# A change to a kernel

A Trainium2 kernel in Tile. Each change is traced through the code before it is run; then its result is given, and at the end why.

## The inputs

From the reference program:

~~~python
D_MODEL = 1024
BATCH = 1
SEQ = 256
DEPTH = 2
N_A_LAYERS = DEPTH // 2
N_B_LAYERS = DEPTH - N_A_LAYERS
A_CHUNK = 128
A_GROUPS = 8
A_WIDTH = 2 * D_MODEL
A_GROUP_DIM = A_WIDTH // A_GROUPS
B_HEADS = 16
B_HEAD_DIM = D_MODEL // B_HEADS
B_BLOCK = 256
B_TOPK = 3
B_QCHUNK = 32
N_EXPERTS = 64
TOP_K = 8
N_GROUPS = 8
TOPK_GROUPS = 4
EXPERT_DIM = 256
SHARED_DIM = 256
ROUTED_SCALE = 2.5
MOE_ROW_BLOCK = 128
RMS_EPS = 1e-6
LN_EPS = 1e-5
NEG_INF = -1e30
kernel_name = 'hybrid_gmlp_moba_moe_yoco'
_drawn_inputs = setup_inputs
def setup_inputs(seed: int = 0) -> dict:
    key = jax.random.key(seed)
    ks = jax.random.split(key, 32)
    f32 = jnp.float32
    def nrm(k, shape, s):
        return jax.random.normal(k, shape, f32) * s
    D = D_MODEL
    return {
        'x': nrm(ks[0], (BATCH, SEQ, D), 1.0),
        'c': nrm(ks[1], (BATCH, D), 1.0),
        'ada_w': nrm(ks[2], (DEPTH, D, 6 * D), 0.2 * D ** -0.5),
        'ada_b': nrm(ks[3], (DEPTH, 6 * D), 0.02),
        'norm_mix': 1.0 + nrm(ks[4], (DEPTH, D), 0.02),
        'norm_ffn': 1.0 + nrm(ks[5], (DEPTH, D), 0.02),
        'a_w_in': nrm(ks[6], (N_A_LAYERS, D, 2 * A_WIDTH), D ** -0.5),
        'a_b_in': nrm(ks[7], (N_A_LAYERS, 2 * A_WIDTH), 0.02),
        'a_ln_g': 1.0 + nrm(ks[8], (N_A_LAYERS, A_WIDTH), 0.02),
        'a_ln_b': nrm(ks[9], (N_A_LAYERS, A_WIDTH), 0.02),
        'a_w_s': nrm(ks[10], (N_A_LAYERS, A_GROUPS, A_CHUNK, A_CHUNK), 0.5 * A_CHUNK ** -0.5),
        'a_b_s': 1.0 + nrm(ks[11], (N_A_LAYERS, A_GROUPS, A_CHUNK), 0.02),
        'a_w_out': nrm(ks[12], (N_A_LAYERS, A_WIDTH, D), A_WIDTH ** -0.5),
        'kv_norm': 1.0 + nrm(ks[13], (D,), 0.02),
        'kv_ada_w': nrm(ks[14], (D, 2 * D), 0.2 * D ** -0.5),
        'kv_ada_b': nrm(ks[15], (2 * D,), 0.02),
        'kv_w_k': nrm(ks[16], (D, D), D ** -0.5),
        'kv_w_v': nrm(ks[17], (D, D), D ** -0.5),
        'b_w_q': nrm(ks[18], (N_B_LAYERS, D, D), D ** -0.5),
        'b_w_o': nrm(ks[19], (N_B_LAYERS, D, D), D ** -0.5),
        'moe_router': nrm(ks[20], (DEPTH, D, N_EXPERTS), D ** -0.5),
        'moe_bias': nrm(ks[21], (DEPTH, N_EXPERTS), 0.01),
        'moe_w_gate': nrm(ks[22], (DEPTH, N_EXPERTS, D, EXPERT_DIM), D ** -0.5),
        'moe_w_up': nrm(ks[23], (DEPTH, N_EXPERTS, D, EXPERT_DIM), D ** -0.5),
        'moe_w_down': nrm(ks[24], (DEPTH, N_EXPERTS, EXPERT_DIM, D), EXPERT_DIM ** -0.5),
        'sh_w_gate': nrm(ks[25], (DEPTH, D, SHARED_DIM), D ** -0.5),
        'sh_w_up': nrm(ks[26], (DEPTH, D, SHARED_DIM), D ** -0.5),
        'sh_w_down': nrm(ks[27], (DEPTH, SHARED_DIM, D), SHARED_DIM ** -0.5),
        'final_norm': 1.0 + nrm(ks[28], (D,), 0.02),
    }
def setup_inputs(seed=0):
    import zlib
    import numpy as np
    out = dict(_drawn_inputs(seed))
    spreads = {}
    factors = {'norm_mix': 8.0,
     'norm_ffn': 3.374,
     'a_b_in': 8.0,
     'a_ln_g': 8.0,
     'a_ln_b': 8.0,
     'a_b_s': 8.0,
     'kv_norm': 8.0,
     'kv_ada_w': 3.145,
     'kv_ada_b': 8.0,
     'final_norm': 2.739}
    for name, (base, spread) in spreads.items():
        noise = np.random.default_rng([zlib.crc32(name.encode()), seed]).standard_normal(out[name].shape)
        drawn = base * np.exp(spread * noise) if base else spread * noise
        out[name] = __import__('jax').numpy.asarray(drawn.astype(out[name].dtype))
    for name, factor in factors.items():
        out[name] = (out[name] * factor).astype(out[name].dtype)
    return out
~~~

## The kernel

This version passes the check below. Parts that the changes do not touch are left out, as marked.

~~~python
from contextlib import ExitStack, nullcontext
import concourse.bass as bass
import concourse.tile as tile
from concourse import mybir
from concourse.bass import ds
from concourse._compat import with_exitstack
F32 = mybir.dt.float32
F32R = mybir.dt.float32r
BF16 = mybir.dt.bfloat16
I32 = mybir.dt.int32
AF = mybir.ActivationFunctionType
ALU = mybir.AluOpType
AX = mybir.AxisListType
P = 128
D = 1024
KT = 8
NE = 64
NJ = 96
RMS_EPS = 1e-6
# ... lines 20 to 25 stand in the diff
    n = NE - s0
    dyn = [160, 128, 128, 128] + [96] * 7 + [64] * 18
    dyn += [32] * (n - len(dyn))
    caps += dyn[:n]
    odd = [k for k in range(s0, NE) if caps[k] % 64]
    items = [[k] for k in range(s0, NE) if caps[k] % 64 == 0]
    first = [list(range(a, min(a + 2, s0))) for a in range(0, s0, 2)]
    for p in first:
        if len(p) == 1 and caps[p[0]] % 64:
# ... lines 35 to 38 left out
    items.sort(key=cost)
# ... lines 40 to 50 left out
    for k in seq:
        c = caps[k]
        base = 0
# ... lines 54 to 64 left out
    for blk in blocks:
        if len(blk) == 1:
            k, base, _ = blk[0]
            units += [(k, base), (k, base + 32)]
        else:
            for s in blk:
                units.append((s[0], s[1]) if s else (NE + 1, 0))
    while len(units) % 8:
# ... lines 73 to 78 stand in the diff
    import numpy as np
    cols = []
    at = 0
    def add(name, a):
        nonlocal at
        a = np.broadcast_to(np.asarray(a, np.float32), (P, np.shape(a)[-1]))
        _TAB[name] = (at, a.shape[1])
        at += a.shape[1]
        cols.append(a)
    p = np.arange(P)[:, None]
    add("iota", np.arange(P)[None, :])
# ... lines 90 to 96 stand in the diff
        ub = np.array([u[1] for u in units])
        nb = len(units) // 2
        s = np.arange(P) % 64
        idx = np.stack([ub[2 * b + s // 32] + s % 32 + 1 for b in range(nb)], axis=1)
        add(f"idx{l}", idx)
        e = np.arange(NE)
        key = np.where(e < STATIC[l], (NE - e) * 32768, NE - 1 - e)
        add(f"key{l}", key[None, :])
        add(f"kcol{l}", np.concatenate([key, key])[:, None])
        add(f"caps{l}", np.array(caps)[None, :])
# ... lines 107 to 114 left out
def tile_model(ctx: ExitStack, tc: tile.TileContext, A: dict, out: bass.AP):
    nc = tc.nc
    V, S, G, T = nc.vector, nc.scalar, nc.gpsimd, nc.tensor
    cst = ctx.enter_context(tc.tile_pool(name="cst", bufs=1))
    wp = ctx.enter_context(tc.tile_pool(name="wp", bufs=1))
    big = ctx.enter_context(tc.tile_pool(name="big", bufs=5))
    sb = ctx.enter_context(tc.tile_pool(name="sb", bufs=1))
    ps = ctx.enter_context(tc.tile_pool(name="ps", bufs=4, space=bass.MemoryType.PSUM))
    uid = [0]
    def nm(s):
        uid[0] += 1
        return f"{s}_{uid[0]}"
    def b8(shape=(P, KT, 256), dt=F32):
        return big.tile(list(shape), dt, tag="b8", name=nm("b8"))
    def s2(shape, dt=F32):
        return sb.tile(list(shape), dt, tag="s2", name=nm("s2"), bufs=6)
    def h1(shape, dt=F32):
        return sb.tile(list(shape), dt, tag="h1", name=nm("h1"), bufs=5)
    def sm(shape, dt=F32, tag="sm", bufs=5):
        return sb.tile(list(shape), dt, tag=tag, name=nm(tag), bufs=bufs)
    def g4(shape, dt=F32):
        return sb.tile(list(shape), dt, tag="g4", name=nm("g4"), bufs=2)
    def wk(shape=(P, 512), dt=F32):
        return ps.tile(list(shape), dt, tag="wk", name=nm("wk"), bufs=4)
    def accs():
        return [ps.tile([P, 512], F32, tag="acc", name=nm("acc"), bufs=4) for _ in range(4)]
    issued = []
    def after(back=1):
        return tc.issue_after(issued[-back]) if len(issued) >= back else nullcontext()
    def load_w(src, n=6144, xa=None, xb=None):
        wa = wb = None
        with after():
            if n >= 4096:
                wa = (xa or wp).tile([P, 4096], F32, tag="wa", name=nm("wa"), bufs=2 if xa else 3)
                ins = nc.sync.dma_start(wa, src[:, 0:4096])
            if n % 4096:
                wb = (xb or wp).tile([P, 2048], F32, tag="wb", name=nm("wb"), bufs=1 if xb else 3)
                ins = nc.sync.dma_start(wb, src[:, n - 2048:n])
        issued.append(ins.ins)
        return wa, wb
    def load_cols(src, i, n, k=KT):
        wa, wb = load_w(src[:, i * 6144:i * 6144 + n], n)
        if wa is not None:
            wa = wa.rearrange("p (k n) -> p k n", k=k)
        if wb is not None:
# ... lines 160 to 176 stand in the diff
    tab = cst.tile([P, NTAB], F32, name="tab")
    def tb(name, rows=P):
        a, n = _TAB[name]
        return tab[0:rows, a:a + n]
# ... lines 181 to 184 left out
    G.memset(onesf, 1.0)
    ident = cst.tile([P, P], F32, name="ident")
# ... lines 187 to 189 left out
    onesb = cst.tile([P, P], BF16, name="onesb")
# ... lines 191 to 194 left out
    G.affine_select(tri, onesb, [[1, P]], ALU.is_ge, 0.0, base=0, channel_multiplier=-1)
# ... lines 196 to 200 left out
    G.iota(pidxb, [[0, 1]], base=0, channel_multiplier=1, allow_small_or_imprecise_dtypes=True)
    cs = cst.tile([P, KT], F32, name="cs")
    S.activation(cs, pkc("c"), AF.Silu)
    def ada_block(wsrc, biasT, i, dstT, nt=3, gate=None, quiet=False):
        wa, wb = load_w(wsrc, 6144 if nt == 3 else 4096)
        wav = wa.rearrange("p (k n) -> p k n", k=KT)
        sa = s2((P, 512))
        if not quiet:
            V.tensor_scalar(wav[:, 0, :], wav[:, 0, :], cs[:, 0:1], None, ALU.mult)
            for k in range(1, KT):
                V.scalar_tensor_tensor(sa if k == KT - 1 else wav[:, 0, :], wav[:, k, :], cs[:, k:k + 1],
                                       wav[:, 0, :], ALU.mult, ALU.add)
        sb_ = None
        sums = [(wav, sa)] if quiet else []
        if wb is not None:
# ... lines 216 to 226 stand in the diff
        def part(c, n):
            return sa[:, c:c + n] if c < 512 else sb_[:, c - 512:c - 512 + n]
        def finish():
            n = 2 * min([nt] + list(gate or {}))
            for a, b in ((0, min(4, n)), (4, n)):
                if a >= b:
                    continue
                pt = wk((P, b - a))
                for q in range(a, b):
                    T.matmul(pt[:, q - a:q - a + 1], part(q * P, P), onesf[:, 0:1], start=True, stop=True)
                V.tensor_tensor(dstT[:, 6 * i + a:6 * i + b], pt, biasT[:, 6 * i + a:6 * i + b], ALU.add)
            for j, (r, dst) in (gate or {}).items():
                pg = wk((P, 256))
# ... lines 240 to 244 left out
    adaT = [cst.tile([P, 32], F32, name=f"adaT{l}") for l in range(2)]
    kvT = cst.tile([P, 16], F32, name="kvT")
    g1 = [None, None]
    g2 = [None, None]
    def ada(l, i, quiet=False):
        gate = {}
        for j in range(3):
            n = 3 * i + j - 16
            if n == 0:
                g1[l] = g4((P, D))
            if n == 4:
                g2[l] = g4((P, D))
            if n >= 0:
                gate[j] = (8 * l + n, (g1 if n < 4 else g2)[l][:, 256 * (n % 4):256 * (n % 4) + 256])
        return ada_block(A["wada"][l, i], pkc(f"adab{l}"), i, adaT[l], 3, gate, quiet)
    def kvada(i, quiet=False):
        n = 768 if i < 2 else 512
        return ada_block(A["wkva"][:, i * 6144:i * 6144 + n * 8], pkc("kvab"), i, kvT, n // 256, None, quiet)
    def scale_of(sc, norm, name):
# ... lines 264 to 290 stand in the diff
                    T.transpose(pt[:, cc, tt * P:(tt + 1) * P], rt[:, tt, c * P:(c + 1) * P], ident)
                o.append(pt[:, cc, :])
        return o
    def feature_major(rt, a, b):
        o = b8()
        for c, pt in enumerate(transposed(rt)):
            if c % 2 == 0:
                V.tensor_scalar(o[:, c, :], pt, a[:, c:c + 1], b[:, c:c + 1], ALU.mult, ALU.add)
# ... lines 299 to 306 stand in the diff
                t = h1((P, 256))
                V.scalar_tensor_tensor(t, pt, a[:, c:c + 1], hi[:, c, :], ALU.mult, ALU.subtract)
                V.tensor_scalar(lo[:, c, :], t, b[:, c:c + 1], None, ALU.add)
    def project_T(w, src, ep, pool):
        for q in range(w.shape[2] // P):
            h = halves(w[:, :, q * P:(q + 1) * P], pool)
            pu = wk((P, 256))
            for k in range(KT):
                mm3(pu, [h[:, 0, k, :], h[:, 1, k, :]], [src[0][:, k, :], src[1][:, k, :]], k == 0, k == KT - 1)
            ep(q, pu)
    def project(w, src, ep, pool, banks=None):
        for q in range(w.shape[2] // 256):
            pv = [wk((P, 256)) for _ in range(2)]
            for kh in range(2):
                h = halves(w[:, 4 * kh:4 * kh + 4, q * 256:(q + 1) * 256], pool)
                for tt in range(2):
                    for k in range(4):
                        kk = 4 * kh + k
                        c = slice(tt * P, (tt + 1) * P)
                        mm3(pv[tt], [src[0][:, kk, c], src[1][:, kk, c]], [h[:, 0, k, :], h[:, 1, k, :]], kk == 0, kk == KT - 1)
            for tt in range(2):
                ep(q, tt, pv[tt])
    def residual(x, acc, g):
        tmp = []
        for q in range(4):
            tmp.append(s2((P, 512)))
            hs = slice(512 * (q % 2), 512 * (q % 2) + 512)
            V.tensor_tensor(tmp[q], acc[q], g[:, hs], ALU.mult)
# ... lines 335 to 341 stand in the diff
        NU = len(units)
        nblk = len(blocks)
        sc2 = scale_of(adaT[l][:, 24:32], pkc(f"nffn{l}"), f"sc2_{l}")
        sh2 = adaT[l][:, 16:24]
        rw = s2((P, KT, NE))
# ... lines 347 to 353 stand in the diff
            for k in range(KT):
                T.matmul(pl[:, tt, :], hT[:, k, tt * P:(tt + 1) * P], rw[:, k, :], start=(k == 0), stop=(k == KT - 1))
# ... lines 356 to 363 stand in the diff
        ch = om([P, 2, NE])
        V.tensor_tensor(ch, sc, eb.unsqueeze(1).to_broadcast([P, 2, NE]), ALU.add)
        mx = om([P, 2, NE])
        for tt in range(2):
# ... lines 368 to 371 left out
        V.tensor_tensor(gs, mxv[:, :, :, 0], mxv[:, :, :, 1], ALU.add)
        gm = om([P, 2, 8], tag="t2", bufs=6)
        gr = om([P, 2, 8], tag="t2", bufs=6)
        for tt in range(2):
            V.max(gm[:, tt, :], gs[:, tt, :])
        V.memset(gm[:, :, 4:8], -3.0e38)
        for tt in range(2):
# ... lines 379 to 385 left out
        for tt in range(2):
            V.max(t8[:, tt, :], cm[:, tt, :])
        for tt in range(2):
# ... lines 389 to 391 left out
        pc = wk((P, 2, NE))
        T.matmul(pc[:, 0, :], tri, sel[:, 0, :], start=True, stop=True)
        T.matmul(pc[:, 1, :], tri, sel[:, 1, :], start=True, stop=False)
        T.matmul(pc[:, 1, :], onesb, sel[:, 0, :], start=False, stop=True)
        pn = wk((NE, NE + 2))
        for tt in range(2):
            T.matmul(pn[:, 0:NE], c64b, sel[:, tt, :], start=(tt == 0), stop=(tt == 1))
        for tt in range(2):
            T.matmul(pn[:, NE:NE + 1], sel[:, tt, :], c64b[:, 0:1], start=(tt == 0), stop=(tt == 1))
# ... lines 401 to 409 stand in the diff
        jk = om([NE, NE])
        V.tensor_scalar(jk, keyr, keyc, 0.0, ALU.is_gt, ALU.add, accum_out=rank)
        pr = om([NE, NE], BF16, tag="pr", bufs=1)
        V.tensor_scalar(pr, tb("iota", NE)[:, 0:NE], rank, None, ALU.is_equal)
        po = wk((1, NE))
        T.matmul(po, pidxb, pr, start=True, stop=True)
        order = om([1, NE], I32, tag="order", bufs=1)
        V.tensor_copy(order, po)
        pst = wk((NE, 256))
        for tt in range(2):
            T.matmul(pst[:, tt * P:(tt + 1) * P], slot[:, tt, :], identb, start=True, stop=True)
# ... lines 421 to 434 stand in the diff
            V.scalar_tensor_tensor(wsel[:, tt, :], cr[:, tt, :], -2.5e38, sc[:, tt, :], ALU.is_lt, ALU.mult,
                                   accum_out=wsum[:, tt:tt + 1])
        wrec = om([P, 2], tag="t1", bufs=8)
        V.reciprocal(wrec, wsum)
        for tt in range(2):
            V.tensor_scalar(wsel[:, tt, :], wsel[:, tt, :], wrec[:, tt:tt + 1], 2.5, ALU.mult, ALU.mult)
        pgt = wk((NE, 256))
        for tt in range(2):
            T.transpose(pgt[:, tt * P:(tt + 1) * P], wsel[:, tt, :], ident)
        GT = om([NE, 256], tag="GT", bufs=1)
        S.copy(GT, pgt)
        pgu = wk((P, 2, NU))
        for tt in range(2):
            T.matmul(pgu[:, tt, :], GT[:, tt * P:(tt + 1) * P], puf, start=True, stop=True)
        gu = om([P, 2, NU, 2], F32R, tag="gu", bufs=1)
        V.tensor_copy(gu[:, :, :, 0], pgu)
# ... lines 451 to 457 stand in the diff
        jk3 = om([NE, 4], tag="t2", bufs=6)
        V.tensor_scalar(jk3, tb("m64", NE), exc, 0.0, ALU.is_lt, ALU.add, accum_out=ovf)
        ovb = om([NE, 1], BF16, tag="ovb", bufs=1)
        V.tensor_copy(ovb, ovf)
        pv = wk((NE, 2))
        T.matmul(pv[:, 0:1], tris, ovb, start=True, stop=True)
        T.matmul(pv[:, 1:2], onesb[0:NE, 0:NE], ovb, start=True, stop=True)
        ost = om([NE, 2], tag="t1", bufs=8)
        V.tensor_copy(ost, pv)
        ints = om([1, NJ + 1], I32, tag="ints", bufs=1)
        V.tensor_copy(ints[:, NJ:NJ + 1], ost[0:1, 1:2])
        tj = om([NE, NJ])
        V.tensor_scalar(tj, tb("iota", NE)[:, 0:NJ], ost[:, 0:1], None, ALU.subtract)
        inb = om([NE, NJ])
        V.tensor_scalar(inb, tj, 0.0, None, ALU.is_ge)
        ohj = om([NE, NJ], tag="ohj", bufs=1)
        V.scalar_tensor_tensor(ohj, tj, ovf, inb, ALU.is_lt, ALU.mult)
        bmj = om([NE, NJ], tag="bmj", bufs=1)
# ... lines 476 to 480 left out
        T.matmul(pe, pidxb, ohjb, start=True, stop=True)
        V.tensor_copy(ints[:, 0:NJ], pe)
        ends = [f() for f in quiet[:NPRE]]
        swa, swb = load_w(A["wsh"][l], 6144, None if l else own, None if l else own)
        swa = swa.rearrange("p (k n) -> p k n", k=KT)
        swb = swb.rearrange("p (k n) -> p k n", k=2)
        ends += [f() for f in quiet[NPRE:]]
        weights = {}
        def get_w(k):
            while k not in weights:
                kk = seq[len(weights)]
                if kk < STATIC[l]:
                    src = A["wexp"][l * NE + kk]
                else:
                    with after(3):
                        e = nc.sync.value_load(order[0:1, kk:kk + 1], min_val=0, max_val=NE - 1)
                    src = A["wexp"][ds(e + l * NE, 1)].rearrange("o p n -> p (o n)")
                n = len(weights)
# ... lines 499 to 513 stand in the diff
                for tt in range(2):
                    T.matmul(pw[:, q, :], oh[:, tt, q * P:(q + 1) * P],
                             gu[:, tt, u0 + 4 * q:u0 + 4 * q + 4, :].rearrange("p u i -> p (u i)"),
                             start=(tt == 0), stop=(tt == 1))
            wm = om([P, 2, 8], tag="t2", bufs=6)
            V.tensor_tensor(wm, pw, tb("wmask").unsqueeze(1).to_broadcast([P, 2, 8]), ALU.mult)
            wr = om([P, 2], tag="t1", bufs=8)
            V.tensor_reduce(wr, wm, AX.X, ALU.add)
# ... lines 522 to 525 left out
        def gather(g, c):
            oh, pu, ws, hg = groups[g]
            pg = wk((P, 2, 256))
# ... lines 529 to 536 left out
            S.activation(hg[:, 2 * c + 1, :], pg[:, 1, :], AF.Identity, bias=sh2[:, 2 * c + 1:2 * c + 2],
                         scale=sc2[:, 2 * c + 1:2 * c + 2])
        def gate_up(hsrc, segs):
            pg = wk((P, 256))
            for k in range(KT):
                for q in range(2):
                    for a, n, w in segs:
                        T.matmul(pg[64 * q + a:64 * q + a + n, :], hsrc(k, a, a + n), w[0][:, k, q * 256:(q + 1) * 256],
                                 start=(k == 0), stop=(k == KT - 1))
            return pg
        def act(pg, wcol):
            hd = h1((P, 256))
            S.activation(hd[64:128, :], pg[0:64, :], AF.Silu)
            V.scalar_tensor_tensor(hd[64:128, :], pg[64:128, :], wcol, hd[64:128, :], ALU.mult, ALU.mult)
            return hd
        def flip(hd):
            pt = wk((P, 2, 64))
            for k in range(2):
                T.transpose(pt[:, k, :], hd[64:128, k * P:(k + 1) * P], ident[64:128, 64:128])
            ht = om([P, 2, 64], tag="ht", bufs=2)
            S.copy(ht, pt)
            return ht
        def down(ht, segs):
            py = wk()
            for k in range(2):
                for q in range(2):
# ... lines 563 to 574 stand in the diff
            for q in range(2):
                T.matmul(pp[64 * q:64 * q + 64, :], pu, slotT, start=True, stop=True)
            st = h1((P, 256), F32R)
            V.tensor_scalar(st, pp, idx, None, ALU.is_equal)
            return st
        def scatter(st, t01):
            for tt in range(2):
                for hf in range(2):
                    T.matmul(acc[2 * tt + hf], st[:, tt * P:(tt + 1) * P], t01[hf], start=False, stop=True,
                             skip_group_check=True)
# ... lines 585 to 588 left out
            if blk[1] is None:
                return [(0, 64, get_w(blk[0][0]))]
            return [(0, 32, get_w(blk[0][0])), (32, 32, get_w(blk[1][0]))]
        ng = NU // 8
# ... lines 593 to 599 stand in the diff
                for k in range(KT):
                    T.matmul(pg[:, q, :], swa[:, k, q * 256 + f * P:q * 256 + (f + 1) * P], hT[:, k, :],
                             start=(k == 0), stop=(k == KT - 1))
# ... lines 603 to 614 stand in the diff
            st_ht, st_y, st_s = {}, {}, {}
            segs = {}
            for b in range(b0, b1 + 2):
                if b < b1:
                    g, j = divmod(b, 4)
                    if j == 0 and g + 1 < ng:
                        prep(g + 1)
                    segs[b] = segs_of(b)
                    hg = groups[g][3]
                    pg = gate_up(lambda k, a0, a1: hg[:, k, j * 64 + a0:j * 64 + a1], segs[b])
                    hd = act(pg, groups[g][2][64:128, j // 2, j % 2:j % 2 + 1])
                if b0 <= b - 1 < b1:
# ... lines 627 to 688 stand in the diff
        return tc.tile_pool(name=name, bufs=1, reuse_waits="tile")
    later = [lambda i=i: ada(0, i) for i in range(3, 8)]
    later += [lambda: kvada(0)]
# ... lines 692 to 697 left out
    with phase("pb") as pool:
        ends = [ada(0, 0)]
        nc.sync.dma_start(xt, A["x"].rearrange("(a p) d -> p a d", p=P))
        ends += [ada(0, 1), ada(0, 2)]
        nc.sync.dma_start(gb, A["gb"])
        for f in ends:
            f()
        wT = pool.tile([P, 8, P], F32, tag="wT", name="wT")
# ... lines 706 to 712 stand in the diff
        v = [b8((P, 2048)) for _ in range(2)]
        t2 = b8((P, 16, P))
        for q in range(4):
            lnb = s2((2, 512))
            V.memset(lnb, 1.0)
            nc.sync.dma_start(lnb[0:1, :], A["lnb"][:, q * 512:(q + 1) * 512])
            rsb = h1((2, 256))
            nc.sync.dma_start(rsb[1:2, :], A["bs"][:, q * 256:(q + 1) * 256])
            pr = wk((1, 256))
            T.matmul(pr, onesf[:, 0:1], wT[:, 2 * q:2 * q + 2, :].rearrange("s g t -> s (g t)"), start=True, stop=True)
            V.tensor_copy(rsb[0:1, :], pr)
            pt = wk((P, 4, P))
# ... lines 725 to 753 left out
        for tt in range(2):
# ... lines 755 to 764 left out
        acc = accs()
        dc = 0
        for i in range(3):
            wa, wb = load_cols(A["wout"], i, 6144 if i < 2 else 4096, 4)
            for q in range(6 if wb is not None else 4):
# ... lines 770 to 782 left out
                for tt in range(2):
                    for hf in range(2):
                        cs_ = slice(tt * P, (tt + 1) * P)
                        ns_ = slice(hf * 512, (hf + 1) * 512)
                        mm3(acc[2 * tt + hf], [y[:, 0, cs_], y[:, 1, cs_]], [h[:, 0, 0, ns_], h[:, 1, 0, ns_]],
                            dc == 0, dc == 15)
                dc += 1
            fill()
        fill(0)
        residual(xt, acc, g1[0])
# ... lines 793 to 809 stand in the diff
        kT = b8()
        vt = b8((P, 2, D))
        def k_out(c, pu):
            S.copy(kT[:, c, :], pu)
        def v_out(c, tt, pv):
            (V.tensor_copy if tt else S.copy)(vt[:, tt, c:c + 256], pv)
        project_T(got[0][0], hk, k_out, pool)
        project_T(got[0][1], hk, lambda q, pu: k_out(4 + q, pu), pool)
# ... lines 818 to 823 left out
        oT = (b8(dt=F32R), b8(dt=F32R))
        def ac(shape):
            return ps.tile(list(shape), F32, tag="acc", name=nm("acc"), bufs=4)
# ... lines 827 to 880 left out
        project_T(got[2][1], hq, attend, pool)
        fill()
        wa, wb = qkvo(3)
        project_T(wa, hq, lambda q, pu: attend(2 + q, pu), pool)
        fill()
        project_T(wb, hq, lambda q, pu: attend(6 + q, pu), pool)
        wa, wb = qkvo(4)
        fill(0)
# ... lines 889 to 912 stand in the diff
    def cols(v):
        return np.ascontiguousarray(v.reshape(-1, P).T)
    def kmajor(w):
        return w.reshape(-1, P, w.shape[1]).transpose(1, 0, 2)
# ... lines 917 to 964 left out
    A = {k: nc.dram_tensor(f"in_{k}_dram", v.shape, mybir.dt.from_np(v.dtype), kind="ExternalInput").ap()
         for k, v in lay.items()}
# ... lines 967 to 971 left out
~~~

## The check

Each version is built for the chip and then run in the instruction-level simulator with its race detector on. The run must end, and the outputs must be finite and agree with the reference within bounds. A version can fail by a data race, a semaphore race, a deadlock, NaN or inf, wrong values, a read of memory that it has not written, or a refusal by the build. The simulator fills memory that was never written with NaN and refuses most reads of bytes that still belong to an earlier tile. Tile gives a tile its slot at its first write; tiles of one tag take their slots in the order in which the code first writes them, while other ready work may be reordered; a deadlock over slots is found when the kernel is built.

## Change 1, to the kernel above

~~~diff
--- before.py
+++ after.py
@@ -20,6 +20,7 @@
 LN_EPS = 1e-5
 STATIC = (3, 3)
 NPRE = 3
+SDOWN = 2
 LAG = 3.0
 def _plan(s0):
     caps = [96] * s0
@@ -73,6 +74,7 @@
         units.append((NE + 1, 0))
     return caps, seq, blocks, units
 PLANS = [_plan(s) for s in STATIC]
+SAME = [STATIC.index(s) for s in STATIC]
 NUS = [len(p[3]) for p in PLANS]
 _TAB = {}
 def _tab():
@@ -90,7 +92,7 @@
     add("half", p % 64 + 1)
     add("wmask", np.repeat((p // 32 == np.arange(4)[None, :]), 2, axis=1))
     add("m64", 64.0 * np.arange(4)[None, :])
-    for l in range(2):
+    for l in sorted(set(SAME)):
         caps, seq, blocks, units = PLANS[l]
         add(f"rk{l}", np.array([u[0] for u in units])[None, :])
         add(f"base{l}", np.array([u[1] for u in units])[None, :])
@@ -160,17 +162,17 @@
             wb = wb.rearrange("p (k n) -> p k n", k=k if k == KT else 2)
         return wa, wb
     nsplit = [0]
-    def halves(src, pool):
+    def halves(src, pool, eng=None):
         a, b = src.shape[1], src.shape[2]
         t = pool.tile([P, 2, a, b], F32R, tag="scr", name=nm("scr"), bufs=4)
         S.copy(t[:, 0], src)
         nsplit[0] += 1
-        (G if nsplit[0] % 4 == 0 else V).tensor_tensor(t[:, 1], src, t[:, 0], ALU.subtract)
+        (eng or (G if nsplit[0] % 4 == 0 else V)).tensor_tensor(t[:, 1], src, t[:, 0], ALU.subtract)
         return t
     def mm3(out, lhs, rhs, start, stop):
-        T.matmul(out, lhs[0], rhs[0], start=start, stop=False)
-        T.matmul(out, lhs[0], rhs[1], start=False, stop=False)
-        T.matmul(out, lhs[1], rhs[0], start=False, stop=stop)
+        T.matmul(out, lhs[0], rhs[0], start=start, stop=False, skip_group_check=True)
+        T.matmul(out, lhs[0], rhs[1], start=False, stop=False, skip_group_check=True)
+        T.matmul(out, lhs[1], rhs[0], start=False, stop=stop, skip_group_check=True)
     pk = cst.tile([P, NPK], F32, name="pk")
     nc.sync.dma_start(pk, A["pk"])
     xt = cst.tile([P, 2, D], F32, name="xt")
@@ -216,11 +218,8 @@
             sb_ = h1((P, 256))
             sums.append((wb.rearrange("p (k n) -> p k n", k=KT), sb_))
         for w, o in sums:
-            if quiet:
-                for k in range(KT):
-                    S.activation(w[:, k, :], w[:, k, :], AF.Copy, scale=cs[:, k:k + 1])
-            else:
-                G.tensor_tensor(w, w, cs.unsqueeze(2).to_broadcast([P, KT, w.shape[2]]), ALU.mult)
+            for k in range(KT):
+                S.activation(w[:, k, :], w[:, k, :], AF.Copy, scale=cs[:, k:k + 1])
             for k in (4, 2):
                 G.tensor_tensor(w[:, 0:k, :], w[:, 0:k, :], w[:, k:2 * k, :], ALU.add)
             G.tensor_tensor(o, w[:, 0, :], w[:, 1, :], ALU.add)
@@ -264,27 +263,41 @@
         a = cst.tile([P, KT], F32, name=name)
         V.scalar_tensor_tensor(a, sc, 1.0, norm, ALU.add, ALU.mult)
         return a
-    def rstd_of(x, junk):
-        ss = sm([P, 4], tag="t1", bufs=8)
-        for q in range(4):
-            tt, hs = q // 2, slice(512 * (q % 2), 512 * (q % 2) + 512)
-            S.activation(junk[:, tt, hs], x[:, tt, hs], AF.Square, accum_out=ss[:, q:q + 1])
+    def pieces(x):
+        return [x[:, q // 2, 512 * (q % 2):512 * (q % 2) + 512] for q in range(4)]
+    def rstd_of(xs, junk):
         ms = sm([P, 2], tag="t1", bufs=8)
-        V.tensor_tensor(ms, ss[:, 0:4:2], ss[:, 1:4:2], ALU.add)
-        V.tensor_scalar(ms, ms, 1.0 / D, RMS_EPS, ALU.mult, ALU.add)
+        ss = sm([P, 2], tag="t1", bufs=8)
+        st = sm([P, 2, 6], tag="st", bufs=1)
+        for q in range(2):
+            V.bn_stats(st[:, q, :], xs[q])
+            S.activation(pieces(junk)[2 + q], xs[2 + q], AF.Square, accum_out=ss[:, q:q + 1])
+        mv = sm([P, 2], tag="t1", bufs=8)
+        V.bn_aggr(mv, st)
+        V.scalar_tensor_tensor(ms[:, 0:1], mv[:, 0:1], mv[:, 0:1], mv[:, 1:2], ALU.mult, ALU.add)
+        V.scalar_tensor_tensor(ms[:, 1:2], ss[:, 0:1], 1.0, ss[:, 1:2], ALU.mult, ALU.add)
+        V.tensor_scalar(ms[:, 1:2], ms[:, 1:2], 1.0 / D, None, ALU.mult)
+        V.tensor_scalar(ms, ms, RMS_EPS, None, ALU.add)
         r = sm([P, 2], tag="t1", bufs=8)
         G.tensor_tensor(r, ms, mhalf, ALU.pow)
         return r
-    def normed(x):
+    def normed(xs):
         rt = b8((P, 2, D))
-        r = rstd_of(x, rt)
-        V.tensor_scalar(rt[:, 0, :], x[:, 0, :], r[:, 0:1], None, ALU.mult)
-        S.activation(rt[:, 1, :], x[:, 1, :], AF.Copy, scale=r[:, 1:2])
+        r = rstd_of(xs, rt)
+        ro = pieces(rt)
+        for q in (0, 2, 1, 3):
+            if q < 2:
+                V.tensor_scalar(ro[q], xs[q], r[:, 0:1], None, ALU.mult)
+            else:
+                S.activation(ro[q], xs[q], AF.Copy, scale=r[:, 1:2])
         return rt, r
-    def transposed(rt, tag="wk"):
+    def keep(xs):
+        for q, o in enumerate(pieces(xt)):
+            (V.tensor_copy if q % 2 else S.copy)(o, xs[q])
+    def transposed(rt, tags=("wk",) * 4):
         o = []
         for c2 in range(KT // 2):
-            pt = ps.tile([P, 2, 256], F32, tag=tag, name=nm(tag), bufs=4)
+            pt = ps.tile([P, 2, 256], F32, tag=tags[c2], name=nm(tags[c2]), bufs=4)
             for cc in range(2):
                 for tt in range(2):
                     c = 2 * c2 + cc
@@ -299,8 +312,8 @@
             else:
                 S.activation(o[:, c, :], pt, AF.Identity, bias=b[:, c:c + 1], scale=a[:, c:c + 1])
         return o
-    def feature_major_halves(rt, mods, outs, tag="wk"):
-        pts = transposed(rt, tag)
+    def feature_major_halves(rt, mods, outs, tags=("wk",) * 4):
+        pts = transposed(rt, tags)
         for (hi, lo), (a, b) in zip(outs, mods):
             for c, pt in enumerate(pts):
                 S.activation(hi[:, c, :], pt, AF.Identity, bias=b[:, c:c + 1], scale=a[:, c:c + 1])
@@ -335,7 +348,7 @@
         for q, eng in enumerate((V, V, V, V)):
             xs = x[:, q // 2, 512 * (q % 2):512 * (q % 2) + 512]
             eng.tensor_tensor(xs, xs, tmp[q], ALU.add)
-    def moe(l, own, quiet):
+    def moe(l, own, xs, inps, quiet):
         def om(shape, dt=F32, tag="sm", bufs=5):
             return own.tile(list(shape), dt, tag=tag, name=nm(tag), bufs=bufs)
         caps, seq, blocks, units = PLANS[l]
@@ -347,7 +360,7 @@
         nc.sync.dma_start(rw, A["router"][l].rearrange("p (k e) -> p k e", k=KT))
         eb = om([P, NE], tag="eb", bufs=1)
         nc.sync.dma_start(eb, A["ebias"][l:l + 1, :].to_broadcast([P, NE]))
-        rt, r = normed(xt)
+        rt, r = normed(xs)
         hT = feature_major(rt, sc2, sh2)
         pl = wk((P, 2, NE))
         for tt in range(2):
@@ -356,8 +369,14 @@
         rh = b8((P, 2, D), F32R)
         rl = b8((P, 2, D), F32R)
         for tt in range(2):
-            S.activation(rh[:, tt, :], xt[:, tt, :], AF.Copy, scale=r[:, tt:tt + 1])
+            for hf in range(2):
+                S.activation(rh[:, tt, 512 * hf:512 * hf + 512], xs[2 * tt + hf], AF.Copy, scale=r[:, tt:tt + 1])
             V.tensor_tensor(rl[:, tt, :], rt[:, tt, :], rh[:, tt, :], ALU.subtract)
+        if inps:
+            keep(xs)
+        acc = accs()
+        for q, x in enumerate(pieces(xt)):
+            T.matmul(acc[q], ident, x, start=True, stop=True, skip_group_check=True)
         sc = om([P, 2, NE])
         S.activation(sc, pl, AF.Tanh, scale=0.5)
         V.tensor_scalar(sc, sc, 0.5, 0.5, ALU.mult, ALU.add)
@@ -401,9 +420,9 @@
         slot = om([P, 2, NE], BF16, tag="slot", bufs=1)
         V.tensor_tensor(slot, pc, sel, ALU.mult)
         keyr = om([NE, NE])
-        V.tensor_tensor(keyr, pn[:, 0:NE], tb(f"key{l}", NE), ALU.add)
+        V.tensor_tensor(keyr, pn[:, 0:NE], tb(f"key{SAME[l]}", NE), ALU.add)
         keyc = om([NE, 1], tag="t1", bufs=8)
-        V.tensor_tensor(keyc, pn[:, NE:NE + 1], tb(f"kcol{l}", NE), ALU.add)
+        V.tensor_tensor(keyc, pn[:, NE:NE + 1], tb(f"kcol{SAME[l]}", NE), ALU.add)
         cnt = om([NE, 1], tag="cnt", bufs=1)
         V.tensor_scalar(cnt, pn[:, NE:NE + 1], 1.0 / 64.0, None, ALU.mult)
         rank = om([NE, 1], tag="rank", bufs=1)
@@ -421,14 +440,14 @@
         slotT = om([NE, 256], BF16, tag="slotT", bufs=1)
         V.tensor_copy(slotT, pst)
         puf = om([NE, NU], tag="puf", bufs=1)
-        V.tensor_scalar(puf, tb(f"rk{l}", NE), rank, None, ALU.is_equal)
+        V.tensor_scalar(puf, tb(f"rk{SAME[l]}", NE), rank, None, ALU.is_equal)
         pub = om([NE, NU], BF16, tag="pub", bufs=1)
         V.tensor_copy(pub, puf)
         psu = wk((P, 2, NU))
         for tt in range(2):
             T.matmul(psu[:, tt, :], slotT[:, tt * P:(tt + 1) * P], pub, start=True, stop=True)
         slotU = om([P, 2, NU], tag="slotU", bufs=1)
-        V.tensor_tensor(slotU, psu, tb(f"base{l}").unsqueeze(1).to_broadcast([P, 2, NU]), ALU.subtract)
+        V.tensor_tensor(slotU, psu, tb(f"base{SAME[l]}").unsqueeze(1).to_broadcast([P, 2, NU]), ALU.subtract)
         wsel = om([P, 2, NE])
         wsum = om([P, 2], tag="t1", bufs=8)
         for tt in range(2):
@@ -451,7 +470,7 @@
         V.tensor_tensor(gu[:, :, :, 1], pgu, gu[:, :, :, 0], ALU.subtract)
         capc = om([NE, 1], tag="t1", bufs=8)
         jk2 = om([NE, NE])
-        V.scalar_tensor_tensor(jk2, pr, 1.0, tb(f"caps{l}", NE), ALU.mult, ALU.mult, accum_out=capc)
+        V.scalar_tensor_tensor(jk2, pr, 1.0, tb(f"caps{SAME[l]}", NE), ALU.mult, ALU.mult, accum_out=capc)
         exc = om([NE, 1], tag="t1", bufs=8)
         V.tensor_tensor(exc, cnt, capc, ALU.subtract)
         ovf = om([NE, 1], tag="t1", bufs=8)
@@ -499,15 +518,23 @@
                 wa, wb = load_w(src, 6144, own if n % 5 in (2, 4) else None, own if n % 4 == 3 else None)
                 weights[kk] = (wa.rearrange("p (k n) -> p k n", k=KT), wb.rearrange("p (k n) -> p k n", k=2))
             return weights[k]
+        gate = g2[l]
+        G.tensor_tensor(swb, swb, gate.unsqueeze(1).to_broadcast([P, 2, D]), ALU.mult)
+        def shared_down():
+            for k in range(2):
+                for tt in range(2):
+                    for hf in range(2):
+                        T.matmul(acc[2 * tt + hf], hid[:, k, tt * P:(tt + 1) * P], swb[:, k, hf * 512:(hf + 1) * 512],
+                                 start=False, stop=True, skip_group_check=True)
         groups = {}
         def prep(g):
             u0 = 8 * g
-            oh = s2((P, 2, 256), F32R)
+            oh = om([P, 2, 256], F32R, tag="oh", bufs=1)
             V.tensor_tensor(oh.rearrange("p t (u i) -> p t u i", i=32),
                             slotU[:, :, u0:u0 + 8].unsqueeze(3).to_broadcast([P, 2, 8, 32]),
                             tb("iota")[:, 1:33].unsqueeze(1).unsqueeze(1).to_broadcast([P, 2, 8, 32]), ALU.is_equal)
             pu = om([NE, 8, 32], BF16, tag="pu", bufs=2)
-            V.tensor_scalar(pu, tb(f"rk{l}", NE)[:, u0:u0 + 8].unsqueeze(2).to_broadcast([NE, 8, 32]),
+            V.tensor_scalar(pu, tb(f"rk{SAME[l]}", NE)[:, u0:u0 + 8].unsqueeze(2).to_broadcast([NE, 8, 32]),
                             rank, None, ALU.is_equal)
             pw = wk((P, 2, 8))
             for q in range(2):
@@ -563,12 +590,16 @@
                     for a, n, w in segs:
                         T.matmul(py[64 * q + a:64 * q + a + n, :], ht[:, k, a:a + n], w[1][:, k, q * 512:(q + 1) * 512],
                                  start=(k == 0), stop=(k == 1))
+            yg = s2((P, 512))
+            for q in range(2):
+                V.tensor_tensor(yg[64 * q:64 * q + 64, :], py[64 * q:64 * q + 64, :],
+                                gate[64 * q:64 * q + 64, 512 * q:512 * q + 512], ALU.mult)
             t0 = s2((P, 512), F32R)
-            S.copy(t0[0:64, :], py[0:64, :])
-            V.tensor_tensor(t0[64:128, :], py[0:64, :], t0[0:64, :], ALU.subtract)
+            S.copy(t0[0:64, :], yg[0:64, :])
+            V.tensor_tensor(t0[64:128, :], yg[0:64, :], t0[0:64, :], ALU.subtract)
             t1 = s2((P, 512), F32R)
-            S.copy(t1[64:128, :], py[64:128, :])
-            V.tensor_tensor(t1[0:64, :], py[64:128, :], t1[64:128, :], ALU.subtract)
+            S.copy(t1[64:128, :], yg[64:128, :])
+            V.tensor_tensor(t1[0:64, :], yg[64:128, :], t1[64:128, :], ALU.subtract)
             return t0, t1
         def place(pu, idx):
             pp = wk((P, 256))
@@ -593,7 +624,7 @@
         prep(0)
         for c in range(4):
             gather(0, c)
-        hid = s2((P, 2, 256))
+        hid = g4((P, 2, 256))
         for f in range(2):
             pg = ps.tile([P, 2, 256], F32, tag="acc", name=nm("acc"), bufs=4)
             for q in range(2):
@@ -603,12 +634,6 @@
             sg = h1((P, 256))
             S.activation(sg, pg[:, 0, :], AF.Silu)
             V.tensor_tensor(hid[:, f, :], pg[:, 1, :], sg, ALU.mult)
-        acc = accs()
-        for k in range(2):
-            for tt in range(2):
-                for hf in range(2):
-                    T.matmul(acc[2 * tt + hf], hid[:, k, tt * P:(tt + 1) * P], swb[:, k, hf * 512:(hf + 1) * 512],
-                             start=(k == 0), stop=(k == 1), skip_group_check=True)
         for f in ends:
             f()
         def run(b0, b1):
@@ -627,62 +652,65 @@
                     st_y[b - 1] = down(st_ht.pop(b - 1), segs[b - 1])
                 if b < b1:
                     st_ht[b] = flip(hd)
-                    i0, _ = _TAB[f"idx{l}"]
+                    i0, _ = _TAB[f"idx{SAME[l]}"]
                     st_s[b] = place(groups[g][1][:, 2 * j:2 * j + 2, :].rearrange("e u i -> e (u i)"),
                                     tab[:, i0 + b:i0 + b + 1])
                 if b0 <= b - 2 < b1:
                     scatter(st_s.pop(b - 2), st_y.pop(b - 2))
                 if b < b1 and g + 1 < ng:
                     gather(g + 1, j)
+                if b == SDOWN:
+                    shared_down()
         nov = nc.values_load(ints[0:1, NJ:NJ + 1], min_val=0, max_val=NJ)
         run(0, nblk)
         issued.clear()
-        with tc.For_i(0, nov, 1, iteration_sync="staggered") as iv:
-            e = nc.sync.value_load(ints[0:1, ds(iv, 1)], min_val=0, max_val=NE - 1)
-            wa, wb = load_w(A["wexp"][ds(e + l * NE, 1)].rearrange("o p n -> p (o n)"), 6144, own, own)
-            w = (wa.rearrange("p (k n) -> p k n", k=KT), wb.rearrange("p (k n) -> p k n", k=2))
-            oc = om([NE, 2], tag="t1", bufs=8)
-            V.tensor_copy(oc[:, 0:1], ohj[:, ds(iv, 1)])
-            V.tensor_copy(oc[:, 1:2], bmj[:, ds(iv, 1)])
-            ob = om([NE, NE], BF16, tag="ob", bufs=1)
-            V.tensor_copy(ob, oc[:, 0:1].to_broadcast([NE, NE]))
-            bb = om([NE, P], BF16, tag="bb", bufs=1)
-            V.tensor_copy(bb, oc[:, 1:2].to_broadcast([NE, P]))
-            pq = wk((P, 8))
-            for tt in range(2):
-                T.matmul(pq[:, tt:tt + 1], slotT[:, tt * P:(tt + 1) * P], ob[:, 0:1], start=True, stop=True)
-                T.matmul(pq[:, 2 + tt:3 + tt], GT[:, tt * P:(tt + 1) * P], oc[:, 0:1], start=True, stop=True)
-            T.matmul(pq[:, 4:5], bb, onesb[0:NE, 0:1], start=True, stop=True)
-            q5 = om([P, 8], tag="q5", bufs=1)
-            V.tensor_copy(q5[:, 0:5], pq[:, 0:5])
-            V.tensor_scalar(q5[:, 0:2], q5[:, 0:2], q5[:, 4:5], None, ALU.subtract)
-            gr2 = om([P, 2, 2], F32R, tag="gr2", bufs=1)
-            V.tensor_copy(gr2[:, :, 0], q5[:, 2:4])
-            V.tensor_tensor(gr2[:, :, 1], q5[:, 2:4], gr2[:, :, 0], ALU.subtract)
-            oh = s2((P, 2, 2, 64), F32R)
-            for tt in range(2):
-                V.tensor_scalar(oh[:, tt], tb("iota")[:, 1:65].unsqueeze(1).to_broadcast([P, 2, 64]), q5[:, tt:tt + 1],
-                                None, ALU.is_equal)
-            pw = wk((P, 2))
-            for tt in range(2):
-                T.matmul(pw, oh[:, tt].rearrange("p r i -> p (r i)"), gr2[:, tt, :], start=(tt == 0), stop=(tt == 1))
-            wc = om([P, 1], tag="t1", bufs=8)
-            V.tensor_reduce(wc, pw, AX.X, ALU.add)
-            hg = s2((P, KT, 64))
-            for d in range(KT):
-                pg = wk((P, 64))
-                n = 0
+        with tc.If(nov > 0):
+            with tc.For_i(0, nov, 1) as iv:
+                e = nc.sync.value_load(ints[0:1, ds(iv, 1)], min_val=0, max_val=NE - 1)
+                wa, wb = load_w(A["wexp"][ds(e + l * NE, 1)].rearrange("o p n -> p (o n)"), 6144, own, own)
+                w = (wa.rearrange("p (k n) -> p k n", k=KT), wb.rearrange("p (k n) -> p k n", k=2))
+                oc = om([NE, 2], tag="t1", bufs=8)
+                V.tensor_copy(oc[:, 0:1], ohj[:, ds(iv, 1)])
+                V.tensor_copy(oc[:, 1:2], bmj[:, ds(iv, 1)])
+                ob = om([NE, NE], BF16, tag="ob", bufs=1)
+                V.tensor_copy(ob, oc[:, 0:1].to_broadcast([NE, NE]))
+                bb = om([NE, P], BF16, tag="bb", bufs=1)
+                V.tensor_copy(bb, oc[:, 1:2].to_broadcast([NE, P]))
+                pq = wk((P, 8))
                 for tt in range(2):
-                    for half in (rh, rl):
-                        T.matmul(pg, half[:, tt, d * P:(d + 1) * P], oh[:, tt, 0, :], start=(n == 0), stop=(n == 3))
-                        n += 1
-                V.tensor_scalar(hg[:, d, :], pg, sc2[:, d:d + 1], sh2[:, d:d + 1], ALU.mult, ALU.add)
-            sg = [(0, 64, w)]
-            pg = gate_up(lambda k, a0, a1: hg[:, k, a0:a1], sg)
-            y = down(flip(act(pg, wc[64:128, :])), sg)
-            ic = om([P, 1], tag="t1", bufs=8)
-            V.tensor_tensor(ic, tb("half"), q5[:, 4:5], ALU.add)
-            scatter(place(ob, ic), y)
+                    T.matmul(pq[:, tt:tt + 1], slotT[:, tt * P:(tt + 1) * P], ob[:, 0:1], start=True, stop=True)
+                    T.matmul(pq[:, 2 + tt:3 + tt], GT[:, tt * P:(tt + 1) * P], oc[:, 0:1], start=True, stop=True)
+                T.matmul(pq[:, 4:5], bb, onesb[0:NE, 0:1], start=True, stop=True)
+                q5 = om([P, 8], tag="q5", bufs=1)
+                V.tensor_copy(q5[:, 0:5], pq[:, 0:5])
+                V.tensor_scalar(q5[:, 0:2], q5[:, 0:2], q5[:, 4:5], None, ALU.subtract)
+                gr2 = om([P, 2, 2], F32R, tag="gr2", bufs=1)
+                V.tensor_copy(gr2[:, :, 0], q5[:, 2:4])
+                V.tensor_tensor(gr2[:, :, 1], q5[:, 2:4], gr2[:, :, 0], ALU.subtract)
+                oh = s2((P, 2, 2, 64), F32R)
+                for tt in range(2):
+                    V.tensor_scalar(oh[:, tt], tb("iota")[:, 1:65].unsqueeze(1).to_broadcast([P, 2, 64]), q5[:, tt:tt + 1],
+                                    None, ALU.is_equal)
+                pw = wk((P, 2))
+                for tt in range(2):
+                    T.matmul(pw, oh[:, tt].rearrange("p r i -> p (r i)"), gr2[:, tt, :], start=(tt == 0), stop=(tt == 1))
+                wc = om([P, 1], tag="t1", bufs=8)
+                V.tensor_reduce(wc, pw, AX.X, ALU.add)
+                hg = s2((P, KT, 64))
+                for d in range(KT):
+                    pg = wk((P, 64))
+                    n = 0
+                    for tt in range(2):
+                        for half in (rh, rl):
+                            T.matmul(pg, half[:, tt, d * P:(d + 1) * P], oh[:, tt, 0, :], start=(n == 0), stop=(n == 3))
+                            n += 1
+                    V.tensor_scalar(hg[:, d, :], pg, sc2[:, d:d + 1], sh2[:, d:d + 1], ALU.mult, ALU.add)
+                sg = [(0, 64, w)]
+                pg = gate_up(lambda k, a0, a1: hg[:, k, a0:a1], sg)
+                y = down(flip(act(pg, wc[64:128, :])), sg)
+                ic = om([P, 1], tag="t1", bufs=8)
+                V.tensor_tensor(ic, tb("half"), q5[:, 4:5], ALU.add)
+                scatter(place(ob, ic), y)
         issued.clear()
         return acc
     def phase(name):
@@ -706,7 +734,7 @@
         nc.sync.dma_start(wT, A["ws"].rearrange("s (g t) -> s g t", g=8))
         G.affine_select(wT, wT, [[0, 8], [1, P]], ALU.is_ge, 0.0, base=0, channel_multiplier=-1)
         scm = scale_of(adaT[0][:, 8:16], pkc("nmix0"), "scm0")
-        rt, _ = normed(xt)
+        rt, _ = normed(pieces(xt))
         hT = [pool.tile([P, KT, 256], F32R, tag="hh", name=nm("hh"), bufs=2) for _ in range(2)]
         feature_major_halves(rt, [(scm, adaT[0][:, 0:8])], [hT])
         uT = [b8() for _ in range(2)]
@@ -793,17 +821,17 @@
     def qkvo(i):
         return load_cols(A["wqkvo"], i, 6144 if i < 5 else 2048)
     with phase("pm0") as own:
-        acc = moe(0, own, [lambda i=i: kvada(i, True) for i in (1, 2)] + [lambda i=i: ada(1, i, True) for i in range(3)])
+        acc = moe(0, own, pieces(xt), False, [lambda i=i: kvada(i, True) for i in (1, 2)] + [lambda i=i: ada(1, i, True) for i in range(3)])
     got = [qkvo(i) for i in range(3)]
-    residual(xt, acc, g2[0])
     with phase("pe") as pool:
         later += [lambda i=i: ada(1, i) for i in range(3, 7)]
         scm = scale_of(adaT[1][:, 8:16], pkc("nmix1"), "scm1")
         sck = scale_of(kvT[:, 8:16], pkc("kvn"), "sck")
-        rt, _ = normed(xt)
+        rt, _ = normed(acc)
         hk = [b8(dt=F32R) for _ in range(2)]
         hq = [pool.tile([P, KT, 256], F32R, tag="hh", name=nm("hh"), bufs=2) for _ in range(2)]
-        feature_major_halves(rt, [(sck, kvT[:, 0:8]), (scm, adaT[1][:, 0:8])], [hk, hq], "acc")
+        keep(acc)
+        feature_major_halves(rt, [(sck, kvT[:, 0:8]), (scm, adaT[1][:, 0:8])], [hk, hq], ("wk", "wk", "acc", "acc"))
         msk = sm([P, P], tag="msk", bufs=1)
         G.memset(msk, 0.0)
         G.affine_select(msk, msk, [[-1, P]], ALU.is_ge, -1.0e30, base=0, channel_multiplier=1)
@@ -889,24 +917,34 @@
         _, wc = qkvo(5)
         attend(8, None)
         attend(9, None)
-        for w, c0 in ((wa, 0), (wb, 512), (wc, 768)):
-            def o_out(q, tt, pv, c0=c0):
-                c = c0 + 256 * q
-                tmp = h1((P, 256))
-                V.tensor_tensor(tmp, pv, g1[1][:, c:c + 256], ALU.mult)
-                xs = xt[:, tt, c:c + 256]
-                G.tensor_tensor(xs, xs, tmp, ALU.add)
-            project(w, oT, o_out, pool)
-    fn = g4((P, D))
+        acc = accs()
+        for q, x in enumerate(pieces(xt)):
+            T.matmul(acc[q], ident, x, start=True, stop=True, skip_group_check=True)
+        c = 0
+        for w in (wa, wb, wc):
+            for q in range(w.shape[2] // 256):
+                hf, off = divmod(c, 512)
+                for kh in range(2):
+                    wq = w[:, 4 * kh:4 * kh + 4, q * 256:(q + 1) * 256]
+                    G.tensor_tensor(wq, wq, g1[1][:, c:c + 256].unsqueeze(1).to_broadcast([P, 4, 256]), ALU.mult)
+                    h = halves(wq, pool, V)
+                    for tt in range(2):
+                        for k in range(4):
+                            cs_ = slice(tt * P, (tt + 1) * P)
+                            mm3(acc[2 * tt + hf][:, off:off + 256], [oT[0][:, 4 * kh + k, cs_], oT[1][:, 4 * kh + k, cs_]],
+                                [h[:, 0, k, :], h[:, 1, k, :]], False, True)
+                c += 256
+    with phase("pm1") as own:
+        acc = moe(1, own, acc, True, [lambda: ada(1, 7, True)])
+    fn = b8((P, D))
     nc.sync.dma_start(fn, A["fnorm"].to_broadcast([P, D]))
-    with phase("pm1") as own:
-        acc = moe(1, own, [lambda: ada(1, 7, True)])
-    residual(xt, acc, g2[1])
     yt = b8((P, 2, D))
-    r = rstd_of(xt, yt)
-    for tt in range(2):
-        V.scalar_tensor_tensor(yt[:, tt, :], xt[:, tt, :], r[:, tt:tt + 1], fn, ALU.mult, ALU.mult)
-        nc.sync.dma_start(out[tt * P:(tt + 1) * P, :], yt[:, tt, :])
+    r = rstd_of(acc, yt)
+    yo = pieces(yt)
+    for q in range(4):
+        c = slice(512 * (q % 2), 512 * (q % 2) + 512)
+        V.scalar_tensor_tensor(yo[q], acc[q], r[:, q // 2:q // 2 + 1], fn[:, c], ALU.mult, ALU.mult)
+        nc.sync.dma_start(out[q // 2 * P:(q // 2 + 1) * P, c], yo[q])
 def _layout(inputs):
     import numpy as np
     f = {k: np.asarray(v) for k, v in inputs.items()}
~~~

### Trace

**Step 1. Inventory, in diff order.**
- `SDOWN = 2`, `SAME`: `STATIC = (3, 3)` gives `SAME = [0, 0]`. The tables `rk/base/idx/key/kcol/caps` are built for layer 0 only and read as `{SAME[l]}`.
- `halves` gains `eng`; `mm3` gains `skip_group_check`.
- `ada_block`: the product on `w` moves from G to S.
- `rstd_of`: two pieces use `bn_stats`/`bn_aggr` (new tag `st`, bufs 1), two use Square. `normed` takes pieces; `keep` copies pieces to `xt`; `transposed` takes four tags.
- `moe(l, own, xs, inps, quiet)`: `acc = accs()` and four identity matmuls now come right after the router. `swb` is scaled by `gate = g2[l]`. `shared_down` is deferred to block 2 of `run`.
- `prep`: `oh` moves from `s2` to own tag `oh`, bufs 1. `down`: a new `yg` (s2) carries the gated product. `hid`: s2 becomes g4.
- The old `acc = accs()` after `hid` is removed; the overflow loop is wrapped in `If` and loses "staggered".
- `pe`: `residual` is gone, `normed(acc)`, `keep(acc)`. The output projection accumulates into `acc` seeded from `xt`. `fn` moves from g4 to b8; the tail reads `acc`.

**Step 2. Tables.** Is any name read but not built? Keys with index 0 are added by `sorted(set(SAME))`, that is [0], and every printed read uses `SAME[l]` = 0. Both plans come from `_plan(3)`, so the numbers agree.

**Step 3. `ada_block`, `rstd_of`.** `S.activation(..., AF.Copy, scale=cs[:, k:k + 1])` is the line the quiet path already had, on SBUF operands. In the non-quiet case `wav[:, 0, :]` goes through V and `sums` holds only `wb`, so nothing is multiplied twice.
For piece q in 0, 1 (token tile 0), mean² + variance is the mean square; for pieces 2, 3 the two sums are added and divided by 1024. Both columns get RMS_EPS. `bn_stats` takes 512 elements, 6 outputs per piece, and `st` is [P, 2, 6]. Every column of `ms` is written before `V.tensor_scalar(ms, ms, RMS_EPS, ...)`.

**Step 4. The acc tag in `moe(0)`.** `ps.tile([P, 512], F32, tag="acc", ..., bufs=4)`: each tile is 2 KiB, one bank, and `accs()` makes four, all the slots of the tag. In the changed order the four are first written by
`T.matmul(acc[q], ident, x, start=True, stop=True, skip_group_check=True)` for q = 0..3, before routing.
Who needs a fifth slot while these live? The `hid` loop still says
`pg = ps.tile([P, 2, 256], F32, tag="acc", name=nm("acc"), bufs=4)`, twice, for f = 0 and 1. P × 2 × 256 fp32 is again one bank.
Before the change `acc = accs()` stood after this loop, so both `pg` tiles had been consumed by then. That is the removed block.

**Step 5. Can a slot come free before f = 0?** A tile's release follows its last accessor. For `acc[0]` these include `shared_down`, `scatter` for every block, the overflow loop's `scatter`, and the read in `normed(acc)` after `moe` returns.
Walk: q = 0..3 take slots 0..3. At f = 0, `pg` is to be written by `T.matmul(pg[:, q, :], swa..., hT...)`; zero slots are free. It needs the release of one `acc` tile, hence `shared_down`. That reads `hid[:, k, ...]`, whose writer `V.tensor_tensor(hid[:, f, :], pg[:, 1, :], sg, ALU.mult)` reads the same unplaced `pg`. The cycle is `pg` → release of `acc[q]` → `shared_down` → `hid` → `pg`.
Can the scheduler let `pg` go first instead? Tiles of one tag are first written in code order, and the identity matmuls come earlier in code. So all four `acc` tiles precede `pg` on every schedule. Finding: a slot deadlock, met while the kernel is built.

**Step 6. The gate in `moe(1)`.** When is `g2[1]` complete? n = 3i + j − 16: i = 6, j = 2 gives n = 4, columns 0..255; i = 7 gives n = 5, 6, 7, columns 256..1023. `ada(1, 7, True)` is layer 1's quiet item, and its `finish` is what fills the gate columns. It is invoked at `for f in ends: f()`, after `G.tensor_tensor(swb, swb, gate...)`. For l = 1 that multiply therefore reads columns 256..1023 ahead of their write. The gate writes themselves stand in a left-out part, but their destination slice is passed through `gate[j]`. This is a second fault, a read of unwritten data in layer 1. Layer 0's gate comes from `ada(0, 3..7)` in `later`, filled before `moe(0)` as far as shown.

**Step 7. Other slots.** g4 has two: `g1[0]` and `g2[0]` are live first; `hid` takes the slot of `g1[0]`, whose last printed read is `residual(xt, acc, g1[0])`. `g1[1]` begins at i = 5 of `ada(1, ...)`, in `pe`, after `hid` is done. No cycle arises there.
In `pe`, `transposed` takes two wk and two acc tiles; `keep(acc)` stands before them, so the old `acc` has had its readers. At `moe(1)`, `keep(xs)` precedes `accs()`, so the input tiles can be released before the new four.

**Step 8. Operands.** `yg` is a V product of one PSUM and one SBUF input; the lines `t0[64:128, :]` and `t1[0:64, :]` then read two SBUF inputs starting in the same quadrant (0 and 0, 64 and 64). The G multiplies on `swb` and `wq` touch SBUF only; the Trainium skill's PSUM page bars GpSimd from PSUM, and none of these does.
Accumulating onto the seed: the identity matmul has `start=True` over a whole bank, so the bits are set and `start=False` adds. In `pe`, the 256-column halves both add onto that seed.
Own gains 2 KiB for `oh` per partition and `tab` shrinks by a layer's tables; the total cannot be formed.

**Step 9. Weighing.** The acc cycle is certain on every schedule and lies in `moe(0)`, found over slots at the build. The unwritten gate columns would be met only when running layer 1, so later. A space refusal is only possible, with no printed total behind it. The forecast is a deadlock.

Verdict before the run: it deadlocks (chance of passing: 3 in 100).

### Result

The version deadlocked.

~~~text
DeadlockException: Deadlock detected!
Tile acc_366_2391 (needed by I-2392, InstMatmult from kernel.py::632) is waiting for a slot of tag 'acc' of pool 'ps' (bufs=4); all of that tag's slots are held by acc_281_2059, acc_282_2060, acc_283_2061, acc_284_2062.
Tile pu_433_2764 (needed by I-2765, InstTensorScalarPtr from kernel.py::537) is waiting for a slot of tag 'pu' of pool 'pm0' (bufs=2); all of that tag's slots are held by pu_355_2331, pu_380_2493.
Tile oh_432_2762 (needed by I-2763, InstTensorTensor from kernel.py::533) is waiting for a slot of tag 'oh' of pool 'pm0' (bufs=1); all of that tag's slots are held by oh_379_2491.
Tile wb_440_2790 (needed by I-2791, InstDMACopy from kernel.py::154) is waiting for a slot of tag 'wb' of pool 'pm0' (bufs=1); all of that tag's slots are held by wb_345_2270.
If the tiles on a line above must be live at the same time, raise bufs= for their tag or give some of them another tag.
  line 1006, in kernel: with tile.TileContext(nc) as tc:
~~~

## Trying a fix

Steps 4 and 5 found it: acc_366, needed by the matmul of line 632, is the `pg` of `hid`, and acc_281 to acc_284 are the early `acc`. `pg` needs another tag. Step 6's early read of `g2[1]` by the `swb` product is mended too.

~~~diff
--- before.py
+++ after.py
@@ -520,5 +520,4 @@
             return weights[k]
         gate = g2[l]
-        G.tensor_tensor(swb, swb, gate.unsqueeze(1).to_broadcast([P, 2, D]), ALU.mult)
         def shared_down():
             for k in range(2):
@@ -627,5 +626,5 @@
         hid = g4((P, 2, 256))
         for f in range(2):
-            pg = ps.tile([P, 2, 256], F32, tag="acc", name=nm("acc"), bufs=4)
+            pg = wk((P, 2, 256))
             for q in range(2):
                 for k in range(KT):
@@ -637,4 +636,5 @@
         for f in ends:
             f()
+        G.tensor_tensor(swb, swb, gate.unsqueeze(1).to_broadcast([P, 2, D]), ALU.mult)
         def run(b0, b1):
             st_ht, st_y, st_s = {}, {}, {}
~~~

Each `pg` takes one of four `wk` banks and leaves it after two reads, so `hid` no longer waits for `acc`. The `swb` product now follows every `finish` and still precedes `shared_down`. No tile is added. What remains is `swb`, holding its `wb` slot until block 2 while later experts queue for it, and the untotalled space of `own`. A pass is more likely than not. Chance of passing: 77 in 100.

The patched version passed the check.

The run confirms that the patched version builds and passes; it was not run on a chip. The patch cures the fault for the check and keeps the early seed of `acc`. It gives up one bank's worth of `wk` slack per `pg`, and the `swb` product's earlier place. Seeding `acc` after the `hid` loop would break the same cycle, but no run shown here tries it. Neither the change of tag nor the move of the `swb` product was tested alone, and how `finish` writes the gate rests on left-out lines.

## Why change 1 failed

The deciding rule stands in the section on the check: tiles of one tag are first written in code order, and a deadlock over slots is found when the kernel is built. No scheduling freedom could put `pg` ahead of the seeds. The message also lists waits for `pu`, `oh` and `wb`. The patch leaves the slots of those tags as they were and the build ends, so those waits stood behind the one for `acc`.

On a chip. The build stops while the instructions are being ordered, so no program exists and nothing reaches a chip.

The trace in hindsight. The forecast of a deadlock was right, and steps 4 and 5 decided it. Step 6's second fault was never run by itself: the first build stopped before it, and the patched version moves the `swb` product below the `ends` loop. That finding rests partly on the left-out lines of `finish`. Step 7 leaned on left-out lines for the g4 order; the patched version passed with that order unchanged.

To carry over. When a change moves the first writes of long-lived tiles earlier, list every other tile of that tag first written between the old and new place. Check whether the tag has slots left for them and, if not, whether the release of a slot depends on those tiles. When a read of a tile is added, check that the calls that write the bytes it reads stand before it.
